# A change to a kernel

A Trainium2 kernel in raw Bass. Each change is traced through the code before it is run; then its result is given, and at the end why.

## The inputs

From the reference program:

~~~python
D_MODEL = 2048
BATCH = 1
SEQ = 256
DEPTH = 1
ATTN_WIDTH = D_MODEL // 2
CONV_WIDTH = D_MODEL - ATTN_WIDTH
D_MIX = ATTN_WIDTH + CONV_WIDTH
DIFF_HEAD_DIM = 64
N_DIFF_HEADS = ATTN_WIDTH // (2 * DIFF_HEAD_DIM)
CONV_KERNEL = 31
Q_BLOCK = 128
PEER_HEADS = 8
PEER_KEYS = 128
N_EXPERTS = PEER_KEYS * PEER_KEYS
PEER_TOPK = 16
PEER_KEY_DIM = 256
PEER_TOK_BLOCK = 64
EPS = 1e-6
IN_COLS = 3 * ATTN_WIDTH + 2 * CONV_WIDTH
kernel_name = "hybrid_diffattn_conformer_peer_block"
_drawn_inputs = setup_inputs
def setup_inputs(seed: int = 0) -> dict:
    key = jax.random.key(seed)
    ks = jax.random.split(key, 24)
    D = D_MODEL
    f32 = jnp.float32
    nrm = lambda k, shape, s: jax.random.normal(k, shape, f32) * s
    gain = lambda k, shape: 1.0 + nrm(k, shape, 0.05)
    return {
        "x": nrm(ks[0], (BATCH, SEQ, D), 1.0),
        "c": nrm(ks[1], (BATCH, D), 1.0),
        "w_ada": nrm(ks[2], (DEPTH, D, 6 * D), 0.2 * D ** -0.5),
        "b_ada": nrm(ks[3], (DEPTH, 6 * D), 0.01),
        "g_pre_mix": gain(ks[4], (DEPTH, D)),
        "g_post_mix": gain(ks[5], (DEPTH, D)),
        "g_pre_ffn": gain(ks[6], (DEPTH, D)),
        "g_post_ffn": gain(ks[7], (DEPTH, D)),
        "w_in": nrm(ks[8], (DEPTH, D, IN_COLS), D ** -0.5),
        "lambda_q1": nrm(ks[9], (DEPTH, DIFF_HEAD_DIM), 0.1),
        "lambda_k1": nrm(ks[10], (DEPTH, DIFF_HEAD_DIM), 0.1),
        "lambda_q2": nrm(ks[11], (DEPTH, DIFF_HEAD_DIM), 0.1),
        "lambda_k2": nrm(ks[12], (DEPTH, DIFF_HEAD_DIM), 0.1),
        "g_subln": gain(ks[13], (DEPTH, 2 * DIFF_HEAD_DIM)),
        "conv_w": nrm(ks[14], (DEPTH, CONV_KERNEL, CONV_WIDTH), CONV_KERNEL ** -0.5),
        "conv_b": nrm(ks[15], (DEPTH, CONV_WIDTH), 0.01),
        "conv_ln_g": gain(ks[16], (DEPTH, CONV_WIDTH)),
        "conv_ln_b": nrm(ks[17], (DEPTH, CONV_WIDTH), 0.01),
        "w_out": nrm(ks[18], (DEPTH, D_MIX, D), D_MIX ** -0.5),
        "peer_wq": nrm(ks[19], (DEPTH, D, PEER_HEADS * PEER_KEY_DIM), D ** -0.5),
        "peer_k1": nrm(ks[20], (DEPTH, PEER_KEYS, PEER_KEY_DIM // 2), (PEER_KEY_DIM // 2) ** -0.5),
        "peer_k2": nrm(ks[21], (DEPTH, PEER_KEYS, PEER_KEY_DIM // 2), (PEER_KEY_DIM // 2) ** -0.5),
        "peer_u": nrm(ks[22], (DEPTH, N_EXPERTS, D), D ** -0.5),
        "peer_v": nrm(ks[23], (DEPTH, N_EXPERTS, D), (PEER_HEADS * PEER_TOPK) ** -0.5),
    }
def setup_inputs(seed=0):
    import zlib
    import numpy as np
    out = dict(_drawn_inputs(seed))
    spreads = {}
    factors = {'g_pre_mix': 3.672,
     'g_post_mix': 4.355,
     'g_post_ffn': 8.0,
     'lambda_q1': 8.0,
     'lambda_k1': 8.0,
     'lambda_k2': 31.777,
     'g_subln': 5.113,
     'conv_b': 8.0,
     'conv_ln_g': 5.733,
     'conv_ln_b': 8.0,
     'lambda_q2': 2.778}
    for name, (base, spread) in spreads.items():
        noise = np.random.default_rng([zlib.crc32(name.encode()), seed]).standard_normal(out[name].shape)
        drawn = base * np.exp(spread * noise) if base else spread * noise
        out[name] = __import__('jax').numpy.asarray(drawn.astype(out[name].dtype))
    for name, factor in factors.items():
        out[name] = (out[name] * factor).astype(out[name].dtype)
    return out
~~~

## The kernel

This version passes the check below. Parts that the changes do not touch are left out, as marked.

~~~python
from contextlib import ExitStack
import math
import concourse.bass as bass
from concourse import mybir
P = 128
D = 2048
T = 256
TD = 192
TS = T - TD
SLICES = P // TS
KC = D // P
HEADS = 8
# ... lines 13 to 15 left out
CONV_CHUNKS = 8
PEER_HEADS = 8
KEYS = 128
# ... lines 19 to 25 left out
RING = 8
UNIT = 1024
UCH = UNIT // P
BLOCKS = D // P
PAIRS = HEADS // 2
QK_BLOCKS = 4
SLOTS = 4
EXPERT_BLOCKS = KEYS
def at(i, step, first):
    return first if i is None else i * step + first
class Phase:
    def __init__(self, before, n, per, plain=()):
# ... lines 38 to 50 left out
PH_UP = Phase(PH_WQ, EXPERT_BLOCKS // 32, 16)
# ... lines 52 to 54 left out
N_A, N_W = 5 * KC, 2 * KC + 6 * PAIRS
W_QKV, W_OUT = KC, KC + 6 * PAIRS
A_GATE, A_FFN = 2 * KC, 3 * KC
MOD_ORDER = list(range(A_GATE))
for p in range(PAIRS):
    MOD_ORDER += [A_GATE + 4 * p, A_GATE + 4 * p + 1] + [A_FFN + p] * (p > 0)
    MOD_ORDER += [A_GATE + 4 * p + 2] + [A_FFN + p] * (p == 0) + [A_GATE + 4 * p + 3]
# ... lines 62 to 67 stand in the diff
B_END = B_UP + EXPERT_BLOCKS
GROUPS = EXPERT_BLOCKS // 4
TOKEN_GROUPS = TD // 4
ROWS = PEER_HEADS * TOPK // SLICES
USE_FIRST, MASK_FIRST, PUT_FIRST = (5, 7, 9, 11, 13, 15), (4, 6, 8, 10, 12, 14), (7, 9, 11, 13, 15, 15)
USE, MASK, PUT = (1, 4, 6, 9, 12, 14), (0, 3, 5, 8, 11, 13), (3, 6, 8, 11, 14, 15)
# ... lines 74 to 87 left out
AXX = mybir.AxisListType.X
def build_block(nc, x, c, c_row, w_ada, w_gate_f, b_cols, g_cols, rows, w_front, lambdas, g_subln, conv_w,
                conv_vecs, peer_wq, peer_keys, peer_u, u_rows, peer_v, out):
    with ExitStack() as ctx:
        def sb(name, shape, dt=F32):
# ... lines 93 to 99 stand in the diff
        def region(start, *shape):
            n = int(math.prod(shape))
            v = big[:, start:start + n]
            if len(shape) == 2:
                v = v.rearrange("p (a b) -> p a b", b=shape[1])
# ... lines 105 to 113 left out
        upad = region(10240, CONV_CHUNKS, T + PAD)
        mix_junk = region(10240, D)
        convT = region(12528, CONV_CHUNKS, T)
        sig = region(14576, CONV_CHUNKS, T)
        conv_sq = region(14576, CONV_CHUNKS, T)
        yT = region(16624, HEADS, T)
# ... lines 120 to 127 left out
        conv_wt = region(24944, CONV_CHUNKS, TAPS)
        conv_v = region(25192, 3, CONV_CHUNKS)
# ... lines 130 to 134 left out
        keysT = region(30080, 2, KEYS)
# ... lines 136 to 138 left out
        s_all = region(12288, 16, 2 * KEYS)
# ... lines 140 to 145 left out
        st = region(rt, 2, KEYS)
        st2 = region(rt + 256, 2, KEYS)
# ... lines 148 to 160 left out
        ix16 = sb("ix16", [P, 2, TOPK], U32)
        pos16 = sb("pos16", [P, 3, TOPK], U32)
        with nc.sbuf_tensor("raw", [P, RING, UNIT], F32) as raw:
            pass
        w_low = sb("w_low", [P, RING, UNIT], F32R)
        with nc.sbuf_tensor("early", [P, 5 * D], F32) as early:
            pass
        a2 = sb("a2", [P, KC * 2 * T], F32R)
        w_hi = sb("w_hi", [P, 2, UNIT], F32R)
        a_pair = a2[:, :].rearrange("p (k m t) -> p k m t", m=2, t=T)
        a_hi, a_lo = a_pair[:, :, 0, :], a_pair[:, :, 1, :]
        gel_first_in = early[:, 0:KC * 2 * T].rearrange("p (q t) -> p q t", t=T)[:, KC:KC + 12, TD:T]
        a_down = a2[:, 0:8 * 2 * TD].rearrange("p (b c) -> p b c", c=2 * TD)
        acc_gate = early[:, 4 * D:5 * D]
        pairs = [raw[:, 2 * n:2 * n + 2, :].rearrange("p a b -> p (a b)") for n in range(RING // 2)]
        mod_slots = pairs
        w_slots = [early[:, n * D:(n + 1) * D] for n in range(4)]
        got = [region(24576 + n * D, D) for n in range(2)] + [early[:, 3072 + n * D:3072 + (n + 1) * D] for n in range(2)]
        ones = sb("ones", [P, P])
        ident = sb("ident", [P, P])
        iota = sb("iota", [P, P])
        cT = sb("cT", [P, KC])
        b_col = sb("b_col", [P, 4, KC])
        g_col = sb("g_col", [P, 2, KC])
        macc = sb("macc", [P, 4, KC])
        modc = sb("modc", [P, 4, KC])
        gsub = sb("gsub", [P, 1])
        x_st = sb("x_st", [P, 2])
        o_st = sb("o_st", [P, 4])
        m_ss, m_st = sb("m_ss", [P, 2, 4]), sb("m_st", [P, 2])
        x2_ss, x2_st = sb("x2_ss", [P, 2, 2]), sb("x2_st", [P, 2])
        f_ss, f_st = sb("f_ss", [P, 2, 4]), sb("f_st", [P, 2])
        sel_T = sb("sel_T", [P, 3, TD])
        stage = sb("stage", [P, 4, TD])
        oh = sb("oh", [P, 8 * P])
        masks = oh[:, :].rearrange("p (a t k) -> p a t k", a=2, k=P)
        gel_in = (oh[:, 0:4 * TD].rearrange("p (a t) -> p a t", t=TD), stage[:, :, :])
        row_ix = sb("row_ix", [P, ROWS], U32)
        row_gate, dots, row_act = sb("row_gate", [P, ROWS]), sb("dots", [P, ROWS]), sb("row_act", [P, ROWS])
        dots_now = sb("dots_now", [P, N_ROUTE_FIRST, 2])
        pair = sel_T[:, 0, :]
        low = sb("low", [P, TD], F32R)
        ident_r = sb("ident_r", [P, P], F32R)
        tiny = sb("tiny", [P, 32])
# ... lines 205 to 208 left out
        ps = ctx.enter_context(nc.psum_tensor("ps", [P, 8, 512], F32))
        x_saved = nc.dram_tensor("x_saved", (P, 2 * D), F32, kind="Internal").ap()
        gate_saved = nc.dram_tensor("gate_saved", (1, D), F32, kind="Internal").ap()
        gel_saved = nc.dram_tensor("gel_saved", (GROUPS, P, 4 * TD), F32, kind="Internal").ap()
        landed = [sem(f"landed{j}") for j in range(RING // 2)]
        mod_first = [sem(f"mod_first{j}") for j in range(SLOTS)]
        mod_in = [sem(f"mod_in{j}") for j in range(SLOTS)]
        w_in = [sem(f"w_in{j}") for j in range(SLOTS)]
        mod_used, w_used = sem("mod_used"), sem("w_used")
# ... lines 218 to 236 left out
        on_ready, oT_ready, y_ready = sem("on_ready"), sem("oT_ready"), sem("y_ready")
        lam_dots, lam_e = sem("lam_dots"), sem("lam_e")
        chan_sum = sem("chan_sum")
        ln_sum, ln_mean, ln_cent, ln_sq, ln_var, ln_root, ln_n, z_ready = (
            sem("ln_sum"), sem("ln_mean"), sem("ln_cent"), sem("ln_sq"), sem("ln_var"), sem("ln_root"),
# ... lines 242 to 247 stand in the diff
        turned, mod_f, h_hi, h_ready = sem("turned"), sem("mod_f"), sem("h_hi"), sem("h_ready")
        h_put = sem("h_put")
        x2_saved, x2_back = sem("x2_saved"), sem("x2_back")
        gate_f_sum, gate_f_made, gate_f_saved, gate_f_back = (sem("gate_f_sum"), sem("gate_f_made"),
                                                              sem("gate_f_saved"), sem("gate_f_back"))
# ... lines 253 to 271 left out
        at_hi, at_lo = sem("at_hi"), sem("at_lo")
        f_sq, f_gated, f_var, f_root, out_ready, out_done = (sem("f_sq"), sem("f_gated"), sem("f_var"),
                                                             sem("f_root"), sem("out_ready"), sem("out_done"))
        N_SMALL, N_LATE = 4, 4
        block = ctx.enter_context(nc.Block())
        def mod_arrived(n):
# ... lines 278 to 283 stand in the diff
        def _(sp):
            def bring(ph, i, w, block0=0, after=None):
                for n in range(ph.blocks):
                    block = ph.block + n
                    if block < RING // 2 and i is None:
                        sp.wait_ge(mod_used, N_A - SLOTS + block + 1)
                    else:
                        sp.wait_ge(split_used, at(i, ph.per, 2 * block - RING + 2))
                    src = w[block0 + n] if i is None else \
                        w[bass.ds(i * ph.blocks + block0 + n, 1)].rearrange("o p n -> (o p) n")
                    sp.dma_start(pairs[block % 4], src).then_inc(landed[block % 4], 16)
# ... lines 295 to 297 left out
            sp.dma_start(c_line, c_row.partition_broadcast(1)).then_inc(line_in, 16)
            for tt in range(2):
                sp.dma_start(x_tok[:, tt, :], x[tt]).then_inc(x_in, 16)
            def w_load(n):
                if n >= SLOTS:
                    sp.wait_ge(w_used, n - SLOTS + 1)
                sp.dma_start(w_slots[n % SLOTS], w_front[n]).then_inc(w_in[n % SLOTS], 16)
            for n in range(A_GATE):
                if n >= SLOTS:
                    sp.wait_ge(mod_used, n - SLOTS + 1)
                sp.dma_start(mod_slots[n % SLOTS], w_ada[n]).then_inc(mod_first[n % SLOTS], 16)
                if n % 2:
                    w_load(n // 2)
            for n in range(KC, N_W):
                w_load(n)
            def gel_group(g, i):
                src = gel_saved[g] if i is None else gel_saved[bass.ds(i * 2 + g, 1)].rearrange("o p n -> (o p) n")
                sp.dma_start(gel_in[g % 2].rearrange("p a t -> p (a t)"), src).then_inc(gel_back[g % 2], 16)
            def gel_first(j, i):
                if j == 7:
                    for half in range(2):
                        sp.wait_ge(gel_out[half], 16 * GROUPS)
                    gel_group(1, None)
                if j == 11:
                    sp.wait_ge(oh_used, TOKEN_GROUPS)
                    gel_group(2, None)
            def gel_next(j, i):
                if j in (3, 11):
                    g = 1 + j // 8
                    sp.wait_ge(at_made, at(i, 2, g - 1))
                    gel_group(g, i)
            def gel_last(j, i):
                if j == 3:
                    sp.wait_ge(at_made, GROUPS - 2)
                    gel_group(GROUPS - 1, None)
                if j == 7:
                    sp.wait_ge(at_lo, GROUPS // 2)
                    sp.dma_start(x_tok.rearrange("p a b -> p (a b)"), x_saved).then_inc(x2_back, 16)
                    sp.dma_start(gate_f, gate_saved[0, :].partition_broadcast(P)).then_inc(gate_f_back, 16)
            def gate_loads(j, i):
# ... lines 338 to 344 stand in the diff
            def gate_last(j, i):
                gate_loads(PH_WQ.s_end + j, None)
            for it in range(PH_WQ.n):
                bring(PH_WQ, it or None, peer_wq, 0, gate_loads)
            for ph, w, block0 in ((PH_UP, peer_u, 0), (PH_MID, peer_u, EXPERT_BLOCKS // 4),
                                  (PH_ROUTE, peer_u, EXPERT_BLOCKS // 2)):
                bring(ph, None, w, block0, gate_last if ph is PH_UP else None)
                with sp.Fori(1, ph.n) as i:
                    bring(ph, i, w, block0)
            for half in range(2):
                sp.wait_ge(gel_out[half], 16)
            sp.dma_start(gel_first_in, gel_saved[0].rearrange("p (q t) -> p q t", t=TS)).then_inc(gel_back[0], 16)
            bring(PH_DOWN, None, peer_v, 0, gel_first)
            with sp.Fori(1, PH_DOWN.n - 1) as i:
                bring(PH_DOWN, i, peer_v, 0, gel_next)
            bring(PH_DOWN, PH_DOWN.n - 1, peer_v, 0, gel_last)
            for n in range(4):
                tt, half = n // 2, slice((n % 2) * UNIT, (n % 2 + 1) * UNIT)
                sp.wait_ge(out_ready, n + 1)
                sp.dma_start(out[tt * P:(tt + 1) * P, half], ff_tok[:, tt, half]).then_inc(out_done, 16)
            sp.wait_ge(out_done, 64)
        @block.gpsimd
        def _(gp):
            gp.memset(ones[:, :], 1.0).then_inc(consts, 1)
            gp.memset(ident[:, :], 0.0).then_inc(pool, 1)
            gp.wait_ge(pool, 1)
            gp.affine_select(out=ident[:, :], in_=ident[:, :], compare_op=ALU.not_equal, fill=1.0, base=0,
                             pattern=[[-1, P]], channel_multiplier=1).then_inc(consts, 1)
            gp.iota(iota[:, :], pattern=[[1, P]], base=0, channel_multiplier=0,
                    allow_small_or_imprecise_dtypes=True).then_inc(consts, 1)
            gp.iota(distm[:, 0:128], pattern=[[-1, 128]], base=0, channel_multiplier=1,
                    allow_small_or_imprecise_dtypes=True).then_inc(pool, 1)
            gp.iota(distm[:, 128:384], pattern=[[-1, 256]], base=128, channel_multiplier=1,
                    allow_small_or_imprecise_dtypes=True).then_inc(pool, 1)
            gp.wait_ge(pool, 3)
            gp.affine_select(out=distm[:, 0:128], in_=distm[:, 0:128], compare_op=ALU.is_ge, fill=FAR, base=0,
                             pattern=[[-1, 128]], channel_multiplier=1).then_inc(consts, 1)
            gp.affine_select(out=distm[:, 128:384], in_=distm[:, 128:384], compare_op=ALU.is_ge, fill=FAR,
                             base=128, pattern=[[-1, 256]], channel_multiplier=1).then_inc(consts, 1)
            gp.memset(upad[:, :, 0:PAD], 0.0).then_inc(consts, 1)
            gp.memset(acc_gate, 0.0).then_inc(pool, 1)
            gp.wait_ge(pool, 4)
            gp.dma_start(acc_gate[0:1, :], rows[0:1, :]).then_inc(bias_in, 16)
# ... lines 388 to 394 stand in the diff
            def gather(n, table, where, done):
                gp.indirect_dma_start(where, None, table, bass.IndirectOffsetOnAxis(ap=row_ix[:, n:n + 1], axis=0))\
                    .then_inc(done, 16)
            v_rows = peer_v.rearrange("b p d -> (b p) d")
            gp.wait_ge(gate_f_saved, 16)
            gp.wait_ge(row_ix_in, 32)
            for n in range(ROWS):
                if n >= 2:
                    gp.wait_ge(row_used, n - 1)
                gather(n, u_rows, got[n % 2], row_in[n % 2])
            for n in range(ROWS):
                if n < 2:
                    gp.wait_ge(row_used, ROWS - 1 + n)
                elif n < 4:
                    gp.wait_ge(split_used, PH_DOWN.s)
                    gp.wait_ge(at_made, 1)
                else:
                    gp.wait_ge(v_row_used, n - 3)
                gather(n, v_rows, got[n % 4], v_row_in[n % 4])
        @block.scalar
        def _(act):
# ... lines 416 to 436 left out
            for b in range(8):
                act.wait_ge(xn_ready, b + 1)
                act.activation(hT[:, 2 * b:2 * b + 2, :].rearrange("p a b -> p (a b)"), ps[:, b, :], ACT.Copy)\
# ... lines 440 to 445 left out
            for ch in range(CONV_CHUNKS):
                if ch < 6:
                    act.wait_ge(glu_done, ch // 2 + 1)
                else:
                    act.wait_ge(w_used, KC)
                act.activation(sig[:, ch, :], ps[:, 4 + ch // 2, (ch % 2) * T:(ch % 2 + 1) * T], ACT.Sigmoid)\
                    .then_inc(sig_ready, 1)
            def put_qk(p, j):
                e = QK_BLOCKS * p + j
                act.wait_ge(w_used, W_QKV + 6 * p + j + 1)
                if p >= 2:
                    act.wait_ge(s_ready, 2 * p - 2)
                act.activation(qk[:, QK_BLOCKS * (p % 2) + j, :], ps[:, e % 2, 0:T], ACT.Copy).then_inc(qk_evac, 1)
            def put_v(p):
                act.wait_ge(w_used, W_QKV + 6 * p + 6)
                if p >= 2:
                    act.wait_ge(o_ready, 2 * p - 2)
                act.activation(v_tok[:, p % 2, :, :].rearrange("p a b -> p (a b)"), ps[:, 4, :], ACT.Copy)\
                    .then_inc(v_evac, 1)
            def exps(h):
                act.wait_ge(neg_max, h + 1)
                for m in range(2):
                    for qb, (a, b) in enumerate(((0, 128), (128, 384))):
# ... lines 469 to 472 left out
            def put_aT(h):
# ... lines 474 to 476 left out
                act.activation(aT[:, h % 2, :], ps[:, 6, 0:384], ACT.Copy).then_inc(aT_copied, 1)
# ... lines 478 to 486 left out
            def head_norm(p):
# ... lines 488 to 490 left out
                for col in range(4):
                    done = act.activation(o_n[:, col // 2, (col % 2) * P:(col % 2 + 1) * P],
                                          ps[:, 7, col * P:(col + 1) * P], ACT.Copy, scale=o_st[:, col:col + 1])
                done.then_inc(on_ready, 1)
            def put_y(p):
                act.wait_ge(oT_ready, p + 1)
                act.activation(yT[:, 2 * p:2 * p + 2, :].rearrange("p a b -> p (a b)"), ps[:, 6, :], ACT.Copy,
                               scale=gsub[:, 0:1]).then_inc(y_ready, 1)
            act.dma_start(g_row, rows[2, :].partition_broadcast(P)).then_inc(g_row_in, 16)
            for p in range(PAIRS):
# ... lines 501 to 523 left out
            act.activation(conv_sq, convT, ACT.Square).then_inc(ln_sq, 1)
            head_squares(HEADS - 2)
            put_aT(HEADS - 1)
            act.wait_ge(ln_var, 1)
            act.activation(stat[:, 1, :], stat[:, 1, :], ACT.Sqrt).then_inc(ln_root, 1)
            for ch in range(CONV_CHUNKS):
                act.wait_ge(ln_n, 1 + ch // 4)
                act.activation(convT[:, ch, :], convT[:, ch, :], ACT.Silu, bias=conv_v[:, 2, ch:ch + 1],
                               scale=conv_v[:, 1, ch:ch + 1]).then_inc(z_ready, 1)
# ... lines 533 to 538 stand in the diff
                col = 2 * half + n % 2
                act.activation(mix_junk[:, n * 512:(n + 1) * 512], ps[:, (MIX_FIRST, MIX_SECOND)[half][n], :], ACT.Square,
                               accum_out=m_ss[:, n // 2, col:col + 1]).then_inc(mix_sq, 1)
            def mix_squares_first():
                act.wait_ge(w_used, W_OUT + 8)
                for k, n in enumerate((2, 3, 0, 1)):
# ... lines 545 to 547 left out
            def mix_squares_tile(tt):
                act.wait_ge(mix_sq, 4 + 2 * tt)
                if tt:
                    act.wait_ge(w_used, N_W)
# ... lines 552 to 560 left out
            def hi(ph, j, i):
# ... lines 562 to 564 left out
                if j % 2 == 0:
                    act.wait_ge(landed[s // 2 % 4], at(i, 16 * ph.blocks // 4, 16 * (s // 8 + 1)))
                if h >= 2 or i is not None:
                    act.wait_ge(hi_used, ph.count(j, i, 2))
                    act.wait_ge(lo_ready, ph.count(j, i, 2))
                act.activation(w_hi[:, h % 2, :], raw[:, s % RING, :], ACT.Copy).then_inc(hi_ready, 1)
# ... lines 571 to 576 stand in the diff
                if n >= 2:
                    act.wait_ge(x2_sq, n - 1)
                act.activation(mix_junk[:, (n % 2) * UNIT:(n % 2 + 1) * UNIT], x_tok[:, n // 2, (n % 2) * UNIT:(n % 2 + 1) * UNIT], ACT.Square,
                               accum_out=x2_ss[:, n // 2, n % 2:n % 2 + 1]).then_inc(x2_sq, 1)
            def x2_sqrt(tt):
# ... lines 582 to 596 left out
            act.wait_ge(w_used, N_W)
# ... lines 598 to 601 left out
            def high_chunk(k):
# ... lines 603 to 606 left out
                act.activation(a_hi[:, k, :], h_full[:, k, :], ACT.Copy).then_inc(h_hi, 1)
# ... lines 608 to 612 left out
            def put_q(blk):
                bank = (MIX_SECOND + MIX_FIRST)[blk // 2]
                act.activation(qT[:, blk, :], ps[:, bank, (blk % 2) * T:(blk % 2 + 1) * T], ACT.Copy)\
                    .then_inc(gemm_evac, 1)
            def copy_scores(k):
                n = (0, 1, 4, 5, 2, 3, 6, 7)[k]
                act.wait_ge(sc_ready, k + 1)
                act.activation(s_all[:, 2 * n:2 * n + 2, :],
                               ps[:, MIX_SECOND[k % 4], :].rearrange("p (a b) -> p a b", a=2), ACT.Copy)\
                    .then_inc(sc_copied, 1)
            act.activation(ident_r[:, :], ident[:, :], ACT.Copy).then_inc(ident_put, 1)
# ... lines 624 to 638 left out
            def put_low(b0, i, per):
                act.wait_ge(split_used, at(i, 2 * per, 2 * b0 + 2))
                act.activation(low[:, :], ps[:, b0 % 2, TD:2 * TD], ACT.Copy).then_inc(low_put, 1)
            def gelu(b0, i, per):
                b = b0 - B_UP
                act.wait_ge(summed, at(i, per, b + 1))
                if b % 2 == 0 and (b >= 4 or i is not None):
                    act.wait_ge(gel_out[b // 2 % 2], at(i, 4 * per, 16 * (b // 4)))
                act.activation(stage[:, b % 4, :], ps[:, b0 % 2, 0:TD], ACT.Gelu).then_inc(gemm_evac, 1)
            def save_pair(b, i, per):
                act.wait_ge(gemm_evac, at(i, per, B_UP + b + 1))
                half = b // 2 % 2
                cols = slice(half * 2 * TD, (half + 1) * 2 * TD)
                dst = gel_saved[b // 4, :, cols] if i is None else \
                    gel_saved[bass.ds(i * (per // 4) + b // 4, 1), :, cols].rearrange("o p n -> (o p) n")
                act.dma_start(dst, stage[:, 2 * half:2 * half + 2, :].rearrange("p a t -> p (a t)"))\
                    .then_inc(gel_out[half], 16)
            def put_weights(g, i):
                act.wait_ge(oh_used, at(i, 6, g + 1))
                act.activation(routed_by_token[:, bass.ds(at(i, 24, 4 * g), 4), :],
                               ps[:, 2 + g % 6, :].rearrange("p (a b) -> p a b", a=4), ACT.Copy).then_inc(w_evac, 1)
# ... lines 660 to 674 left out
            for j in range(PH_UP.per):
# ... lines 676 to 680 left out
                if j == 6:
                    for n in range(2):
                        act.activation(h_twice[:, :, n * TS:(n + 1) * TS], h_full[:, :, TD:T], ACT.Copy)\
# ... lines 684 to 687 left out
                if j == 14:
                    for g in range(4):
                        act.wait_ge(h_turned, g + 1)
                        act.activation(h_tok[:, g * 512:(g + 1) * 512], ps[:, 4 + g, :], ACT.Copy)\
# ... lines 692 to 725 left out
            def high_group(g, i, made):
                act.wait_ge(at_made, made)
                b = 4 * (g % 2)
                act.activation(a_down[:, b:b + 4, P:P + TD], routed_v[:, bass.ds(at(i, 8, 4 * g), 4), :], ACT.Copy)\
                    .then_inc(at_hi, 1)
            def down(i, last=False):
                for j in range(PH_DOWN.per):
                    if i is not None or j >= 2:
# ... lines 734 to 751 left out
            def put_second(b):
                act.wait_ge(split_used, PH_DOWN.s_end - 1 + b // 6)
                act.activation(f_second[:, (b - 4) * 512:(b - 3) * 512], ps[:, b, :], ACT.Copy).then_inc(f_put_act, 1)
# ... lines 755 to 778 left out
        def _(pe):
            def add_low(b, i, per):
                pe.wait_ge(low_put, at(i, per, b - B_UP + 1))
                pe.matmul(ps[:, b % 2, 0:TD], ident_r[:, :], low[:, :], start=False, stop=True,
                          skip_group_check=True).then_inc(summed, 1)
            def product(ph, n, i, ahead=None):
# ... lines 785 to 789 left out
                for half in range(2):
# ... lines 791 to 795 left out
                    if j in ph.plain:
                        for k in range(UCH):
                            kc = half * UCH + k
                            done = pe.matmul(ps[:, b % 2, 0:TD], raw[:, s % RING, k * P:(k + 1) * P],
                                             h_full[:, kc, 0:TD], start=False, stop=False, skip_group_check=True)
# ... lines 801 to 803 left out
                    for k in range(UCH):
                        kc = half * UCH + k
                        done = pe.matmul(ps[:, b % 2, 0:2 * TD].rearrange("p (m t) -> p m t", m=2),
                                         w_hi[:, ph.nth(j) % 2, k * P:(k + 1) * P], a_pair[:, kc, :, 0:TD], start=kc == 0,
                                         stop=False, skip_group_check=True)
                    done.then_inc(hi_used, 1)
                    pe.wait_ge(lo_ready, ph.count(j, i))
                    for k in range(UCH):
                        kc = half * UCH + k
                        done = pe.matmul(ps[:, b % 2, 0:TD], w_low[:, s % RING, k * P:(k + 1) * P], a_hi[:, kc, 0:TD],
                                         start=False, stop=False, skip_group_check=True)
# ... lines 815 to 830 left out
            for k in range(KC):
                n = k
                pe.wait_ge(*w_arrived(n))
                pe.wait_ge(h_made_first, k + 1)
                for ch in range(CONV_CHUNKS):
                    for b in (ch, 8 + ch):
                        done = pe.matmul(ps[:, b // 2, (b % 2) * T:(b % 2 + 1) * T],
                                         w_slots[n % SLOTS][:, b * P:(b + 1) * P], hT[:, k, :],
                                         start=k == 0 and b % 2 == 0, stop=k == KC - 1, skip_group_check=True)
                    if k == KC - 1 and ch in (1, 3, 5):
                        done.then_inc(glu_done, 1)
                done.then_inc(w_used, 1)
            def qk_block(p, j):
# ... lines 844 to 848 left out
                pe.wait_ge(*w_arrived(n))
                for kc in range(KC):
                    done = pe.matmul(ps[:, e % 2, 0:T], w_slots[n % SLOTS][:, kc * P:(kc + 1) * P], hT[:, kc, :],
                                     start=kc == 0, stop=kc == KC - 1)
                done.then_inc(w_used, 1)
            def v_half(p, half):
                n = W_QKV + 6 * p + 4 + half
                pe.wait_ge(*w_arrived(n))
                for k in range(KC // 2):
                    kc = half * (KC // 2) + k
                    for tt in range(2):
                        done = pe.matmul(ps[:, 4, tt * T:(tt + 1) * T], hT[:, kc, tt * P:(tt + 1) * P],
                                         w_slots[n % SLOTS][:, k * T:(k + 1) * T],
                                         start=kc == 0 and tt == 0, stop=kc == KC - 1, skip_group_check=True)
                done.then_inc(w_used, 1)
            def scores(h):
# ... lines 865 to 867 left out
                place = QK_BLOCKS * (h // 2 % 2) + h % 2
                q, k = qk[:, place, :], qk[:, place + 2, :]
# ... lines 870 to 874 left out
            def turn_probs(h):
# ... lines 876 to 878 left out
                if h % 2 == 0 and h:
                    pe.wait_ge(y_ready, h // 2)
# ... lines 881 to 884 left out
            def values(h):
                p, cols = h // 2, slice((h % 2) * P, (h % 2 + 1) * P)
# ... lines 887 to 893 left out
                pe.matmul(ps[:, 7, first], aT[:, h % 2, 0:128], v_tok[:, p % 2, 0, cols], start=True, stop=True)
                pe.matmul(ps[:, 7, second], aT[:, h % 2, 128:256], v_tok[:, p % 2, 0, cols], start=True, stop=False)
                pe.matmul(ps[:, 7, second], aT[:, h % 2, 256:384], v_tok[:, p % 2, 1, cols], start=False,
# ... lines 897 to 903 left out
            for p in range(PAIRS):
# ... lines 905 to 917 left out
                else:
                    pe.wait_ge(glu_ready, CONV_CHUNKS)
# ... lines 920 to 928 left out
            def mixed(place):
                if 6 <= place < 14:
                    return convT[:, place - 6, :]
                return yT[:, place if place < 6 else place - 8, :]
            def mix_step(half, j, banks=range(4)):
                n = W_OUT + 8 * half + j
                pe.wait_ge(*w_arrived(n))
                for k in range(2):
                    place = 2 * j + k
                    if 6 <= place < 14:
                        pe.wait_ge(z_ready, place - 5)
                    else:
                        pe.wait_ge(y_ready, j + 1 if j < 3 else PAIRS)
                    for bank in banks:
                        tt, cols = bank // 2, k * UNIT + (bank % 2) * 512
                        done = pe.matmul(ps[:, (MIX_FIRST, MIX_SECOND)[half][bank], :],
                                         mixed(place)[:, tt * P:(tt + 1) * P], w_slots[n % SLOTS][:, cols:cols + 512],
                                         start=place == 0, stop=place == KC - 1, skip_group_check=True)
                if 3 in banks:
                    done.then_inc(w_used, 1)
                elif j == 7:
                    done.then_inc(mix_first, 1)
            pe.wait_ge(qk_evac, QK_BLOCKS * PAIRS)
            pe.wait_ge(v_evac, PAIRS)
            mix_step(0, 0)
# ... lines 954 to 956 left out
            mix_step(0, 1)
# ... lines 958 to 960 left out
            mix_step(0, 2)
            values(HEADS - 1)
            mix_step(0, 3)
            mix_step(0, 4)
            turn_heads(PAIRS - 1)
            mix_step(0, 5)
            mix_step(0, 6)
            pe.wait_ge(mod_used, MOD_GATES)
            pe.wait_ge(ln_var, 1)
            pe.wait_ge(y_ready, PAIRS)
            for g in range(4):
                done = pe.matmul(ps[:, MIX_SECOND[g], :], ones[:, :], acc_gate[:, g * 512:(g + 1) * 512],
                                 start=True, stop=True)
# ... lines 974 to 984 stand in the diff
            def turn_x2(k, tt):
                return pe.matmul(turned_chunk(k)[:, tt * P:(tt + 1) * P], x_tok[:, tt, k * P:(k + 1) * P],
                                 diag[:, tt, :], start=True, stop=True)
            def query_blocks(u):
                k, banks = u % KC, (MIX_SECOND, MIX_FIRST)[u // KC]
                def part(blk, w, a, m):
                    return pe.matmul(ps[:, banks[blk // 2], (blk % 2) * T:(blk % 2 + 1) * T],
                                     w[:, blk * P:(blk + 1) * P], a[:, k, :],
                                     start=k == 0 and m == 0 and blk % 2 == 0, stop=k == KC - 1 and m == 2,
                                     skip_group_check=True)
                pe.wait_ge(hi_ready, u + 1)
                for blk in range(8):
                    part(blk, w_hi[:, u % 2], a_hi, 0)
                    done = part(blk, w_hi[:, u % 2], a_lo, 1)
                done.then_inc(hi_used, 1)
                pe.wait_ge(lo_ready, u + 1)
                for blk in range(8):
                    done = part(blk, w_low[:, u % RING], a_hi, 2)
# ... lines 1003 to 1022 left out
            def expert_scores(k):
                n = (0, 1, 4, 5, 2, 3, 6, 7)[k]
                for j in range(4):
                    r, half = 2 * n + j // 2, j % 2
                    tt, h = 1 - r // 8, r % 8
                    done = pe.matmul(ps[:, MIX_SECOND[k % 4], j * KEYS:(j + 1) * KEYS],
# ... lines 1029 to 1069 left out
            def weights(g, i):
                pe.wait_ge(oh_ready, at(i, 6, g + 1))
                if i is not None:
# ... lines 1073 to 1077 left out
            def turn_choice():
                pe.wait_ge(sel_ready, 1)
                for n, src in enumerate((idx1, idx2, gates)):
                    flat = src.rearrange("p r k -> p (r k)")
# ... lines 1082 to 1100 left out
            def down(i):
                for j in range(PH_DOWN.per):
# ... lines 1103 to 1107 left out
                    high, lower = w_hi[:, j % 2], w_low[:, j % RING]
                    for m, (tt, a, w) in enumerate(((0, first, high), (0, low, high), (1, second, high),
                                                    (0, first, lower), (1, second, lower))):
# ... lines 1111 to 1113 left out
                        for n in range(2):
                            done = pe.matmul(ps[:, 4 * tt + 2 * (j % 2) + n, :], a, w[:, n * 512:(n + 1) * 512],
                                             start=i is None and blk == 0 and m in (0, 2), stop=False,
                                             skip_group_check=True)
# ... lines 1118 to 1126 left out
            for g in range(4):
                cols = slice(g * 512, (g + 1) * 512)
# ... lines 1129 to 1132 left out
                pe.matmul(ps[:, 4 + g, :], pair[:, 0:P], acc[:, cols], start=True, stop=False, skip_group_check=True)
                pe.matmul(ps[:, 4 + g, :], pair[:, TS:TD], f_second[:, cols], start=False, stop=True,
                          skip_group_check=True).then_inc(f_paired, 1)
        @block.vector
        def _(dve):
# ... lines 1138 to 1144 left out
            def make_masks(g, i):
                if i is not None or g:
# ... lines 1147 to 1155 left out
            def lo(ph, j, i):
                where = MASK if i is not None else MASK_FIRST
                if ph is PH_ROUTE and j in where:
                    make_masks(where.index(j), i)
                s, h = ph.s + j, ph.nth(j)
                if j not in ph.plain:
                    dve.wait_ge(hi_ready, ph.count(j, i))
                    dve.tensor_tensor(w_low[:, s % RING, :], raw[:, s % RING, :], w_hi[:, h % 2, :].bitcast(F32),
                                      ALU.subtract).then_inc(lo_ready, 1)
# ... lines 1165 to 1168 left out
            def dots_at(j, i, halves, row0, per):
# ... lines 1170 to 1172 left out
                first = (0 if row0 == ROW_MID else ROW_ROUTE_FIRST) if i is None else row0 - per
                buf, cols = (first + n) % 2, slice(half * UNIT, (half + 1) * UNIT)
                if half == 0:
                    dve.wait_ge(row_in[buf], at(i, 16 * per // 2, 16 * ((first + n) // 2 + 1)))
                if n == 0 and half == 0:
                    if i is not None or row0 != ROW_MID:
# ... lines 1179 to 1182 left out
                d = dve.tensor_tensor_reduce(got[buf][:, cols], got[buf][:, cols], h_tok[:, cols], 1.0, 0.0, ALU.mult,
# ... lines 1184 to 1191 left out
            def gate_f_step(n):
                g, half = n // 2, slice((n % 2) * UNIT, (n % 2 + 1) * UNIT)
# ... lines 1194 to 1200 left out
            def column_sum(nth):
                n, group, k = MOD_AT[nth], (nth // A_FFN) * 2 + nth % 2, (nth % A_FFN) // 2
                dve.wait_ge(*mod_arrived(n))
                dve.tensor_tensor_reduce(mod_slots[n % SLOTS], mod_slots[n % SLOTS], c_all, 1.0, 0.0, ALU.mult, ALU.add,
                                         macc[:, group, k:k + 1]).then_inc(mod_used, 1)
            def gate_step(k):
# ... lines 1207 to 1213 left out
                dve.scalar_tensor_tensor(acc_gate, mod_slots[n % SLOTS], cT[:, k:k + 1], acc_gate, ALU.mult, ALU.add)\
                    .then_inc(mod_used, 1)
            def column_sums(a, b):
                for nth in range(a, b):
                    column_sum(A_FFN + nth)
# ... lines 1219 to 1245 left out
            def conv_taps(a, b):
                for step in range(a, b):
                    ch, j = 2 * (step // (2 * TAPS)) + step % 2, step % (2 * TAPS) // 2
                    if j == 0:
                        dve.tensor_scalar(convT[:, ch, :], upad[:, ch, 0:T], conv_wt[:, ch, 0:1],
                                          conv_v[:, 0, ch:ch + 1], ALU.mult, ALU.add).then_inc(tap, 1)
                    else:
                        dve.wait_ge(tap, step - 1)
                        dve.scalar_tensor_tensor(convT[:, ch, :], upad[:, ch, j:j + T], conv_wt[:, ch, j:j + 1],
                                                 convT[:, ch, :], ALU.mult, ALU.add).then_inc(tap, 1)
            s_read_m = (s_first, s_read)
            def head_scores(h):
# ... lines 1258 to 1263 left out
                for m in range(2):
                    dve.wait_ge(s_read_m[m], h + 1)
                    for qb, (a, b) in enumerate(((0, 128), (128, 384))):
# ... lines 1267 to 1270 left out
            def head_combine(h):
# ... lines 1272 to 1275 left out
                for qb, (a, b) in enumerate(((0, 128), (128, 384))):
                    done = dve.tensor_scalar(p[:, 1, a:b], p[:, 1, a:b], r[:, 2 + qb:3 + qb], None, ALU.mult)
                link(done)
                for qb, (a, b) in enumerate(((0, 128), (128, 384))):
# ... lines 1280 to 1288 left out
            def sum_channels(src):
                dve.tensor_reduce(stat[:, 1, :], src.rearrange("p c t -> p t c"), AXX, ALU.add).then_inc(chan_sum, 1)
            for ch in range(CONV_CHUNKS):
# ... lines 1292 to 1294 left out
            dve.wait_ge(glu_ready, CONV_CHUNKS)
# ... lines 1296 to 1302 left out
            column_sums(0, 1)
# ... lines 1304 to 1306 left out
            link(dve.tensor_tensor(neg_lam, lam_exp[:, 1:2], lam_exp[:, 0:1], ALU.subtract))
            link(dve.tensor_scalar(neg_lam, neg_lam, -LAMBDA_INIT, None, ALU.add))
            for p in range(1, PAIRS):
# ... lines 1310 to 1317 left out
                column_sums(p, p + 1)
# ... lines 1319 to 1328 left out
            dve.wait_ge(tap, TAPS * CONV_CHUNKS)
            sum_channels(convT)
            column_sums(4, 5)
            dve.wait_ge(ln_sum, 1)
            dve.tensor_scalar(stat[:, 0, :], ps[:, 2, 0:T], 1.0 / (P * CONV_CHUNKS), None, ALU.mult)\
                .then_inc(ln_mean, 1)
            dve.wait_ge(ln_mean, 1)
            dve.tensor_tensor(convT, convT, bcast_t(stat[:, 0, :], 8), ALU.subtract).then_inc(ln_cent, 1)
# ... lines 1337 to 1339 left out
            column_sums(5, 7)
            dve.wait_ge(ln_sum, 2)
            dve.tensor_scalar(stat[:, 1, :], ps[:, 3, 0:T], 1.0 / (P * CONV_CHUNKS), EPS, ALU.mult, ALU.add)\
                .then_inc(ln_var, 1)
            column_sums(7, 8)
            dve.wait_ge(ln_root, 1)
            link(dve.reciprocal(stat[:, 1, :], stat[:, 1, :]))
            dve.wait_ge(ln_cent, 1)
            for half in range(2):
                chans = convT[:, 4 * half:4 * half + 4, :]
                dve.tensor_tensor(chans, chans, bcast_t(stat[:, 1, :], 4), ALU.mult).then_inc(ln_n, 1)
            column_sums(8, 11)
# ... lines 1352 to 1365 stand in the diff
                dve.tensor_tensor(mg[:, n // 2, cols], ps[:, (MIX_FIRST, MIX_SECOND)[half][n], :], gate_row[:, cols],
                                  ALU.mult).then_inc(mix_gated, 1)
            dve.wait_ge(w_used, W_OUT + 8)
            for n in range(4):
# ... lines 1370 to 1376 stand in the diff
                else:
                    dve.wait_ge(mix_first, 1)
                gate_mix(1, 2 * tt)
                dve.wait_ge(mix_sq, 4 + 2 * tt + 1)
                gate_mix(1, 2 * tt + 1)
# ... lines 1382 to 1397 left out
            def residual(n):
                tt, half = n // 2, slice((n % 2) * UNIT, (n % 2 + 1) * UNIT)
# ... lines 1400 to 1414 left out
            column_sums(2 * KC - 1, 2 * KC)
# ... lines 1416 to 1425 left out
            def low_chunk(k):
                dve.wait_ge(h_put, k + 1)
                dve.wait_ge(h_hi, k + 1)
                dve.tensor_tensor(a_lo[:, k, :], h_full[:, k, :], a_hi[:, k, :].bitcast(F32), ALU.subtract)\
# ... lines 1430 to 1441 left out
            def experts(ph, q, i, base, row0):
# ... lines 1443 to 1451 left out
                early = ph is PH_UP and i is None and q == 0
                second = ph is PH_UP and i is None and q == 1
                def lo_first(n):
                    if not early:
                        lo(ph, j0 + n, i)
                if early:
# ... lines 1458 to 1462 left out
                dve.wait_ge(sc_copied, 4 if early else 8)
# ... lines 1464 to 1494 left out
                dve.tensor_scalar(gates[:, bass.ds(r, 1), :].rearrange("p o n -> p (o n)"), top16, top16[:, 0:1],
                                  None, ALU.subtract)
# ... lines 1497 to 1507 left out
            def gate_row_out():
                dve.wait_ge(gate_f_sum, 1)
                dve.wait_ge(g_row_in, 32)
                for g in range(4):
                    cols = slice(g * 512, (g + 1) * 512)
                    dve.tensor_tensor(gate_row[:, cols], ps[:, 4 + g, :], g_row[:, cols], ALU.mult)\
# ... lines 1514 to 1524 left out
            link(dve.scalar_tensor_tensor(expert_f, idx1[:, 0:PEER_HEADS, :], float(KEYS), idx2[:, 0:PEER_HEADS, :],
# ... lines 1526 to 1539 left out
            dve.tensor_copy(sel_T[:, 0:2, :], ps[:, 2, :].rearrange("p (a b) -> p a b", a=2)[:, :, 0:TD])
            link(dve.tensor_copy(sel_T[:, 2, :], ps[:, 3, 0:TD]))
# ... lines 1542 to 1550 left out
            def low_group(g, i):
# ... lines 1552 to 1554 left out
                dve.tensor_tensor(a_down[:, b:b + 4, 0:P], routed_v[:, blocks, 0:P],
                                  a_down[:, b:b + 4, P:2 * P].bitcast(F32), ALU.subtract)
                dve.tensor_tensor(a_down[:, b:b + 4, P + TD:2 * TD], routed_v[:, blocks, P:TD],
                                  a_down[:, b:b + 4, 2 * P:P + TD].bitcast(F32), ALU.subtract).then_inc(at_lo, 1)
# ... lines 1559 to 1570 left out
            def add_row(m, i):
                n, half, cols = m // 2, m % 2, slice((m % 2) * UNIT, (m % 2 + 1) * UNIT)
# ... lines 1573 to 1590 left out
            dve.memset(pair[:, P:TD], 0.0).then_inc(pair_made, 1)
# ... lines 1592 to 1600 left out
            def f_gate(tt, g):
                cols = slice(g * 512, (g + 1) * 512)
# ... lines 1603 to 1689 left out
~~~

## The check

Each version is built for the chip and then run in the instruction-level simulator with its race detector on. The run must end, and the outputs must be finite and agree with the reference within bounds. A version can fail by a data race, a semaphore race, a deadlock, NaN or inf, wrong values, a read of memory that it has not written, or a refusal by the build. The simulator fills memory that was never written with NaN and refuses most reads of bytes that still belong to an earlier tile.

## Change 1, to the kernel above

~~~diff
--- before.py
+++ after.py
@@ -62,6 +62,7 @@
 MOD_GATES = len(MOD_ORDER)
 MOD_ORDER += range(A_FFN + PAIRS, N_A)
 MOD_AT = {nth: n for n, nth in enumerate(MOD_ORDER)}
+SPLIT_STEPS, W_SPLIT = 5, W_OUT + 8
 GATE_AT = [7, 7] + [min(2 * g + 8, g + 22) for g in range(2, KC)]
 MIX_FIRST, MIX_SECOND = (0, 1, 4, 5), (2, 3, 6, 7)
 B_UP = PH_UP.block
@@ -93,7 +94,15 @@
             return ctx.enter_context(nc.sbuf_tensor(name, shape, dt))
         def sem(name):
             return ctx.enter_context(nc.semaphore(name))
-        big = sb("big", [P, KEYS * TD + 3 * D])
+        with nc.sbuf_tensor("big", [P, KEYS * TD + 3 * D], F32) as big:
+            pass
+        sb("below", [P, 14576])
+        z_rest = sb("z_rest", [P, D], F32R)
+        sb("between", [P, D])
+        z_split = sb("z_split", [P, 3 * D], F32R)
+        sb("above", [P, KEYS * TD + 3 * D - 14576 - 5 * D])
+        z_conv = (z_split[:, 0:D], z_split[:, D:2 * D])
+        z_head = (z_split[:, 2 * D:3 * D], z_rest[:, :])
         routed = big[:, 0:KEYS * TD]
         routed_v = routed.rearrange("p (i t) -> p i t", t=TD)
         routed_by_token = routed.rearrange("p (i t) -> p t i", t=TD)
@@ -242,6 +251,8 @@
             sem("ln_n"), sem("z_ready"))
         gate_sum_ready, gate_made = sem("gate_sum_ready"), sem("gate_made")
         mix_first = sem("mix_first")
+        z_hi, z_lo = sem("z_hi"), sem("z_lo")
+        mix_hi, mix_lo, mix_hi_used = sem("mix_hi"), sem("mix_lo"), sem("mix_hi_used")
         mix_sq, mix_gated, m_var, m_root = sem("mix_sq"), sem("mix_gated"), sem("m_var"), sem("m_root")
         x2_ready, x2_sq, x2_var, x2_root, x2_diag = (sem("x2_ready"), sem("x2_sq"), sem("x2_var"),
                                                      sem("x2_root"), sem("x2_diag"))
@@ -278,6 +289,9 @@
             if n < A_GATE:
                 return mod_first[n % SLOTS], 16 * (n // SLOTS + 1)
             return mod_in[n % SLOTS], 16 * ((n - A_GATE) // SLOTS + 1)
+        def split_unit(where, u):
+            start = (W_SPLIT + u // 2) % SLOTS * D + u % 2 * UNIT
+            return where[:, start:start + UNIT]
         def w_arrived(n):
             return w_in[n % SLOTS], 16 * (n // SLOTS + 1)
         @block.sync
@@ -338,7 +352,7 @@
                 u = j + PH_WQ.per * (i or 0)
                 for g in [g for g in range(KC) if GATE_AT[g] == u]:
                     if g < 2:
-                        sp.wait_ge(y_ready, PAIRS)
+                        sp.wait_ge(w_used, N_W)
                     else:
                         sp.wait_ge(ada_used, 2 * (g - 1))
                     sp.dma_start(gate_in_ring[:, g % 2, :], w_gate_f[g]).then_inc(gate_f_in[g % 2], 16)
@@ -388,7 +402,7 @@
             for n in range(A_GATE, N_A):
                 gp.wait_ge(mod_used, max(A_GATE, n - SLOTS + 1))
                 gp.dma_start(mod_slots[n % SLOTS], w_ada[n]).then_inc(mod_in[n % SLOTS], 16)
-            gp.wait_ge(y_ready, PAIRS)
+            gp.wait_ge(w_used, N_W)
             gp.memset(acc_last, 0.0).then_inc(pool, 1)
             gp.wait_ge(pool, 5)
             gp.dma_start(acc_last[0:1, :], rows[1:2, :]).then_inc(last_bias_in, 16)
@@ -533,6 +547,20 @@
             head_squares(HEADS - 1)
             head_norm(PAIRS - 1)
             put_y(PAIRS - 1)
+            act.wait_ge(y_ready, PAIRS)
+            act.wait_ge(z_ready, CONV_CHUNKS)
+            act.activation(z_conv[0], convT.rearrange("p a b -> p (a b)"), ACT.Copy).then_inc(z_hi, 1)
+            act.activation(z_head[0], yT.rearrange("p a b -> p (a b)"), ACT.Copy).then_inc(z_hi, 1)
+            act.wait_ge(gate_sum_ready, 1)
+            def mix_high(u):
+                if u % 2 == 0:
+                    act.wait_ge(*w_arrived(W_SPLIT + u // 2))
+                if u >= 2:
+                    act.wait_ge(mix_hi_used, u - 1)
+                    act.wait_ge(mix_lo, u - 1)
+                act.activation(w_hi[:, u % 2, :], split_unit(early, u), ACT.Copy).then_inc(mix_hi, 1)
+            mix_high(0)
+            mix_high(1)
             act.wait_ge(gate_made, 4)
             act.dma_start(g_row, rows[3, :].partition_broadcast(P)).then_inc(g_row_in, 16)
             def mix_square(half, n):
@@ -571,6 +599,8 @@
             def wq_hi(u):
                 hi(PH_WQ, u % PH_WQ.per, u // PH_WQ.per or None)
             mix_squares_first()
+            for u in range(2, 2 * SPLIT_STEPS):
+                mix_high(u)
             def x2_squares(n):
                 act.wait_ge(x2_ready, n + 1)
                 act.wait_ge(mix_sq, 6 + n // 2 * 2)
@@ -974,11 +1004,34 @@
             done.then_inc(gate_sum_ready, 1)
             mix_step(0, 7)
             pe.wait_ge(gate_made, 4)
-            for j in range(5):
-                mix_step(1, j)
-            for j in range(5, 8):
+            def split_step(j):
+                for k in range(2):
+                    u, place = 2 * j + k, 2 * j + k
+                    src, at_place = (z_conv, place - 6) if 6 <= place < 14 else (z_head, place if place < 6 else place - 8)
+                    def part(bank, m, w):
+                        tt, cols = bank // 2, bank % 2 * 512
+                        return pe.matmul(ps[:, MIX_SECOND[bank], :],
+                                         src[m][:, at_place * T + tt * P:at_place * T + (tt + 1) * P],
+                                         w[:, cols:cols + 512], start=place == 0 and m == 0 and w is high, stop=False,
+                                         skip_group_check=True)
+                    high, lower = w_hi[:, u % 2, :], split_unit(a2, u)
+                    pe.wait_ge(mix_hi, u + 1)
+                    if u == 0:
+                        pe.wait_ge(z_lo, 2)
+                    for bank in range(4):
+                        part(bank, 0, high)
+                    for bank in range(4):
+                        done = part(bank, 1, high)
+                    done.then_inc(mix_hi_used, 1)
+                    pe.wait_ge(mix_lo, u + 1)
+                    for bank in range(4):
+                        done = part(bank, 0, lower)
+                done.then_inc(w_used, 1)
+            for j in range(SPLIT_STEPS):
+                split_step(j)
+            for j in range(SPLIT_STEPS, 8):
                 mix_step(1, j, (0, 1))
-            for j in range(5, 8):
+            for j in range(SPLIT_STEPS, 8):
                 mix_step(1, j, (2, 3))
             def turned_chunk(k):
                 return ps[:, MIX_FIRST[k % 4], 0:T]
@@ -1352,14 +1405,25 @@
             heads_variance(PAIRS - 1)
             column_sums(11, 12)
             heads_scale(PAIRS - 1)
-            column_sums(12, 19)
+            column_sums(12, 14)
+            for n, (src, where) in enumerate(((convT, z_conv), (yT, z_head))):
+                dve.wait_ge(z_hi, n + 1)
+                dve.tensor_tensor(where[1], src.rearrange("p a b -> p (a b)"), where[0].bitcast(F32), ALU.subtract)\
+                    .then_inc(z_lo, 1)
+            column_sums(14, 18)
             dve.wait_ge(gate_sum_ready, 1)
             dve.wait_ge(g_row_in, 16)
             for g in range(4):
                 cols = slice(g * 512, (g + 1) * 512)
                 dve.tensor_tensor(gate_row[:, cols], ps[:, MIX_SECOND[g], :], g_row[:, cols], ALU.mult)\
                     .then_inc(gate_made, 1)
-            column_sums(19, 22)
+            def mix_low(u):
+                dve.wait_ge(mix_hi, u + 1)
+                dve.tensor_tensor(split_unit(a2, u), split_unit(early, u), w_hi[:, u % 2, :].bitcast(F32), ALU.subtract)\
+                    .then_inc(mix_lo, 1)
+            mix_low(0)
+            mix_low(1)
+            column_sums(18, 20)
             dve.wait_ge(gate_made, 4)
             def gate_mix(half, n):
                 cols = slice(half * UNIT + n % 2 * 512, half * UNIT + (n % 2 + 1) * 512)
@@ -1370,7 +1434,12 @@
                 if n >= 2:
                     dve.wait_ge(mix_sq, n - 1)
                 gate_mix(0, n)
-            column_sums(22, 2 * KC - 1)
+            for u in range(2, 2 * SPLIT_STEPS):
+                mix_low(u)
+                if u not in (3, 6):
+                    n = 20 + u - 2 - (u > 3) - (u > 6)
+                    column_sums(n, n + 1)
+            column_sums(26, 2 * KC - 1)
             def gate_tile(tt):
                 if tt:
                     dve.wait_ge(w_used, N_W)
~~~

### Trace

1. The hunks in order.
   - Constants: `SPLIT_STEPS = 5`, `W_SPLIT = W_OUT + 8`.
   - `big` becomes a released allocation, overlaid by `below`, `z_rest`, `between`, `z_split`, `above`.
   - New semaphores `z_hi`, `z_lo`, `mix_hi`, `mix_lo`, `mix_hi_used`, and helper `split_unit`.
   - SP's first two gate loads and GpSimd's `acc_last` memset wait for `w_used >= N_W` instead of `y_ready >= PAIRS`.
   - ScalarE: two copies into `z_conv[0]` and `z_head[0]`, and `mix_high(0..9)` into `w_hi`.
   - TensorE: `split_step(0..4)` replaces `mix_step(1, 0..4)` on banks 2, 3, 6, 7.
   - VectorE: two subtractions into the `z_*[1]` halves, `mix_low(0..9)` into `a2`, and moved `column_sums`.

2. Layout. `big` has 128*192 + 6144 = 30720 columns. `below` covers 0..14576, `z_rest` ..16624, `between` ..18672, `z_split` ..24816. `above` has 30720 - 14576 - 10240 = 5904, ending at 30720. The total is unchanged. The start 58304 bytes is a multiple of 64, and 8192, 24576 and 23616 are as well, so padding is unlikely to shift the parts. The released-then-overlaid form already serves `raw` and `early`. `between` is exactly `yT` (16624, 8*256), and `convT` is 12528..14576. Neither source is overlapped by a z buffer.

3. Is anything live under the z buffers? `z_rest` lies on `sig` and `conv_sq` (14576). `conv_sq` is written before `ln_sq`. `ln_root` then gates `ln_n`, `ln_n` gates `z_ready`, and ScalarE waits `z_ready >= 8` before `z_hi`, so the convolution scratch is finished when VectorE writes there. `z_split` is 3*D. Two things were formerly written after `y_ready >= PAIRS`: `acc_last` (D) and `gate_in_ring` (two of D). Both waits move to `w_used >= N_W`, which fits a 3*D overlap, and attention scratch is dead after the last `put_y`. The definitions of `acc_last`, `gate_in_ring`, `gate_row` and `mg` are left out, so their addresses cannot be confirmed.

4. Does N_W still cover what `y_ready` covered? `N_W = 32 + 24 = 56`. TensorE waits `y_ready >= PAIRS` before the gate sums, which precede every later `w_used`. `split_step` puts `then_inc(w_used, 1)` outside the `k` loop, giving one per step: 48 + 5 = 53. The `(2, 3)` passes add 3, reaching 56. The threshold is met exactly, and implies that the split matmuls have finished reading z.

5. Can the later SP wait hang? SP issues all `w_load(n)` to 55 before `bring(PH_WQ...)`; the gate loads come at u = 7. GpSimd issues every `w_ada` through N_A before its wait. Neither queue holds back a load that step 56 needs.

6. z production. ScalarE waits `y_ready` and `z_ready`, both its own increments, so the reads of `yT` and `convT` have completed producers. VectorE waits `z_hi` n+1 and subtracts into F32R. TensorE at u = 0 waits `z_lo >= 2`, which implies both `z_hi`. The operands are F32R tensors written as F32R, with `.bitcast(F32)` only on the VectorE read. Every operand is in SBUF from partition 0, so the quadrant hang described in the Trainium skill's VectorE page does not arise.

7. `w_hi` against `acc_gate`. `a2` holds 8192 columns and `w_hi` 2048, so `w_hi` is `early[4D:5D]`, which is `acc_gate`. The gate-sum matmuls read it. Does `mix_high(0)` overwrite it early? `act.wait_ge(gate_sum_ready, 1)` stands in front, incremented by the last of those four matmuls, and matmuls complete in order. That access is ordered.

8. Weight units. For u = 0, n = 48: slot 0, columns 0..1024; u = 1: 1024..2048. For u = 5, n = 50: slot 2, 5120..6144. For u = 9, n = 52: slot 0, 1024..2048. The largest end is 8192, within `a2`. `mix_step` used `k*UNIT + (bank%2)*512`, the same placement.
   ScalarE waits `w_arrived` (48: `w_in[0] >= 208`). VectorE waits `mix_hi`, then writes the remainder at the same addresses it reads, element for element. The reload of slot 0 with n = 52 waits `w_used >= 49`, reached by the last `lower` matmul of step 0. That follows `mix_lo` 2, hence also both ScalarE reads. The next increment of `w_in[0]` cannot come before the waits on 208 are past.

9. `w_hi` reuse. At u = 2 ScalarE waits `mix_hi_used >= 1` and `mix_lo >= 1`: both readers of unit 0. At u = 9 it waits for 8 and 8, covering unit 7. The first `hi` units of PH_WQ have no `hi_used` wait; do they overrun unit 8 or 9? They need `landed`, whose load waits `mod_used >= N_A - 3`. That is a late VectorE column sum, after `mix_low(9)`. For TensorE's reads, the call sites are partly left out. After `act.wait_ge(w_used, N_W)` they are safe. `x2_squares` also depends on `gate_mix(1, 0)`, which follows `mix_first`, incremented after all split steps.

10. Cyclic waits, first trips. VectorE ends `heads_scale(3)`, sums 12 and 13, then waits `z_hi`; ScalarE reaches it after `put_y(3)`, which needs only earlier VectorE work. TensorE's gate sums need MOD_GATES = 32 + 20 = 52, already reached by the 16 gate steps and sums 0..3. VectorE then makes `gate_made` 4 and waits `mix_hi` 1 and 2; ScalarE issues both before its own `gate_made` wait. n = 48 needs only `w_used` 45, that is `mix_step(0, 4)`. Then `gate_mix(0, n)` and `mix_squares_first` alternate as before, both sides arriving without needing `mix_high(2)`. After that `mix_high(2)` needs unit 0's readers, `mix_low(2)` follows it, and TensorE follows both. At u = 8, n = 52 needs step 0 only. Nothing circular appears.

11. Column sums. 12-13, 14-17, 18-19; in the loop u = 2 gives 20, u = 4 gives 21, u = 5 gives 22, u = 7 gives 23, u = 8 gives 24, u = 9 gives 25. Then 26-30 and the existing 31. Each runs once and in order, so `MOD_AT` and the slot waits stay matched.

12. PSUM and arithmetic. `start` is true only for u = 0, m = 0, `w is high`, once per bank; `high` is bound before `part` is called and is the same object. Later writes accumulate, and `mix_step(1, 7)` stops. The banks' gate sums were read before `gate_made` 4, for which TensorE waits. Bank 6's earlier `put_y` read is covered by `y_ready`. The products are hi*hi, lo*hi, hi*lo. Places 0..5 read `z_head` at place*T, 6..9 read `z_conv` at (place-6)*T, matching `mixed`. The lost lo*lo term is tiny.

13. Weighing. No fault follows from the printed lines. The riskiest new access is ScalarE's write of `w_hi` over `acc_gate`, closed by `act.wait_ge(gate_sum_ready, 1)`. The remaining doubt is the unseen placement of `gate_row` and `mg` relative to `z_rest` and `z_split`. The forecast is that this version will pass.

Verdict before the run: it passes the check (chance of passing: 80 in 100).

### Result

The version passed the check.

## Why change 1 passed

A near version deadlocked:

~~~text
DeadlockException: Deadlock detected!
simulate(): machine quiescent with 15 timeline(s) still parked — deadlock:
  Core 0: DVE waits for ACT, ACT waits for DVE.
  The program has branches, so an instruction said to be still to come may never run.
  Core 0: DVE is stuck at I-8897 (TensorTensor, kernel.py:1411): z_hi (Sem180) is 0 and must be >= 1. ACT I-1715 (Activation, kernel.py:589) would add 1, but comes 2 instructions aft
~~~

From that version to this one:

~~~diff
--- before.py
+++ after.py
@@ -548,4 +548,18 @@
             head_norm(PAIRS - 1)
             put_y(PAIRS - 1)
+            act.wait_ge(y_ready, PAIRS)
+            act.wait_ge(z_ready, CONV_CHUNKS)
+            act.activation(z_conv[0], convT.rearrange("p a b -> p (a b)"), ACT.Copy).then_inc(z_hi, 1)
+            act.activation(z_head[0], yT.rearrange("p a b -> p (a b)"), ACT.Copy).then_inc(z_hi, 1)
+            act.wait_ge(gate_sum_ready, 1)
+            def mix_high(u):
+                if u % 2 == 0:
+                    act.wait_ge(*w_arrived(W_SPLIT + u // 2))
+                if u >= 2:
+                    act.wait_ge(mix_hi_used, u - 1)
+                    act.wait_ge(mix_lo, u - 1)
+                act.activation(w_hi[:, u % 2, :], split_unit(early, u), ACT.Copy).then_inc(mix_hi, 1)
+            mix_high(0)
+            mix_high(1)
             act.wait_ge(gate_made, 4)
             act.dma_start(g_row, rows[3, :].partition_broadcast(P)).then_inc(g_row_in, 16)
@@ -585,18 +599,4 @@
             def wq_hi(u):
                 hi(PH_WQ, u % PH_WQ.per, u // PH_WQ.per or None)
-            act.wait_ge(y_ready, PAIRS)
-            act.wait_ge(z_ready, CONV_CHUNKS)
-            act.activation(z_conv[0], convT.rearrange("p a b -> p (a b)"), ACT.Copy).then_inc(z_hi, 1)
-            act.activation(z_head[0], yT.rearrange("p a b -> p (a b)"), ACT.Copy).then_inc(z_hi, 1)
-            act.wait_ge(gate_sum_ready, 1)
-            def mix_high(u):
-                if u % 2 == 0:
-                    act.wait_ge(*w_arrived(W_SPLIT + u // 2))
-                if u >= 2:
-                    act.wait_ge(mix_hi_used, u - 1)
-                    act.wait_ge(mix_lo, u - 1)
-                act.activation(w_hi[:, u % 2, :], split_unit(early, u), ACT.Copy).then_inc(mix_hi, 1)
-            mix_high(0)
-            mix_high(1)
             mix_squares_first()
             for u in range(2, 2 * SPLIT_STEPS):
~~~

The easiest place to break is the three-engine handshake around the gate row. VectorE runs `dve.wait_ge(z_hi, n + 1)` before the four `tensor_tensor` instructions that bring `gate_made` to 4. After them it runs `mix_low(0)` and `mix_low(1)`, which wait on `mix_hi`.

ScalarE therefore has to issue both `z_hi` copies before its own `act.wait_ge(gate_made, 4)`. In the passing version both copies, and `mix_high(0)` and `mix_high(1)`, stand ahead of that wait. The wait before those two, `gate_sum_ready`, comes from TensorE matmuls that need `mod_used`, `ln_var` and `y_ready`, none of which depends on `z_hi` or `gate_made`.

In the near version the same block stood after `act.wait_ge(gate_made, 4)`. VectorE stopped with `z_hi` at 0, needing 1, and ScalarE's activation that would add 1 was still to come. The message says that each engine waits for the other. The printed part does not name ScalarE's wait, but by the code ScalarE cannot pass `act.wait_ge(gate_made, 4)` while VectorE stands at `z_hi`, and the copies stand behind that wait.

The deciding rule comes from the code, and the message confirms it: an engine takes its stream in order, so a producer placed behind a wait that its consumer satisfies only after its own wait for that producer never runs. Behaviour on a chip is not run.

The trace in hindsight. The forecast was right. Step 10 decided it: it follows VectorE from the `z_hi` wait to `gate_made`, and notes that ScalarE issues its work "before its own `gate_made` wait". That is exactly the order the near version lacked. Recounted and agreeing: `N_W` 56, `w_used` 48 + 5 + 3, the 208 for slot 0, the `mod_used` wait of 77, and column sums 20 to 25 in the loop.

Step 3 rested on the left-out placement of `gate_row` and `mg`, step 2 on a guess about padding, and step 9 partly on omitted call sites. The pass settles these for the simulator only.

To carry over. When a change adds a handshake between two engines that already wait on each other, list each engine's waits and increments in stream order and check that every new producer stands before any wait that its consumer satisfies only later.
